# Start of the layer: pre-mix normalisation of x, hi/lo split of the first weight chunk, and the semaphore counts between ScalarE, VectorE and TensorE

A Trainium2 kernel in raw Bass, reviewed for correctness before it was run.

## The reference

~~~python
import math
import jax, jax.numpy as jnp
from jax import lax
import numpy as np
D_MODEL = 2048
BATCH = 1
SEQ = 256
DEPTH = 1
D_MIX = D_MODEL
D_ATTN = D_MIX // 2
D_SSM = D_MIX - D_ATTN
QK_HEAD_DIM = 64
V_HEAD_DIM = 2 * QK_HEAD_DIM
N_ATTN_HEADS = D_ATTN // V_HEAD_DIM
D_QK = 2 * N_ATTN_HEADS * QK_HEAD_DIM
SSM_GROUP = 16
N_SSM_GROUPS = D_SSM // SSM_GROUP
SSM_STATE = 64
D_IN = 2 * D_QK + D_ATTN + D_SSM
D_FF = ((8 * D_MODEL // 3) + 255) // 256 * 256
CONV_WIDTH = 3
N_BUCKETS = 32
MAX_DISTANCE = 128
Q_BLOCK = 128
EPS = 1e-6
DT_MIN = 1e-3
DT_MAX = 1e-1
kernel_name = "hymba_style_diffattn_s5_convffn_layer"
def rms_norm(x, g):
    xf = x.astype(jnp.float32)
    y = xf * lax.rsqrt(jnp.mean(xf * xf, axis=-1, keepdims=True) + EPS)
    return (y * g.astype(jnp.float32)).astype(x.dtype)
def t5_causal_bucket(dist):
    n = jnp.maximum(dist, 0)
    max_exact = N_BUCKETS // 2
    nf = jnp.maximum(n, 1).astype(jnp.float32)
    large = max_exact + (jnp.log(nf / max_exact) / math.log(MAX_DISTANCE / max_exact)
                         * (N_BUCKETS - max_exact)).astype(jnp.int32)
    large = jnp.minimum(large, N_BUCKETS - 1)
    return jnp.where(n < max_exact, n, large)
def diff_attention(q, k, v, rel_bias, lam_q1, lam_k1, lam_q2, lam_k2, sub_norm, lambda_init):
    B, S = q.shape[0], q.shape[1]
    H = N_ATTN_HEADS
    nb = S // Q_BLOCK
    lam = (jnp.exp(jnp.sum(lam_q1.astype(jnp.float32) * lam_k1.astype(jnp.float32)))
           - jnp.exp(jnp.sum(lam_q2.astype(jnp.float32) * lam_k2.astype(jnp.float32)))
           + lambda_init)
    k_pos = jnp.arange(S, dtype=jnp.int32)
    q_blocks = (q * (QK_HEAD_DIM ** -0.5)).reshape(B, nb, Q_BLOCK, 2 * H, QK_HEAD_DIM)
    q_blocks = q_blocks.transpose(1, 0, 2, 3, 4)
    def one_block(args):
        qb, i = args
        q_pos = i * Q_BLOCK + jnp.arange(Q_BLOCK, dtype=jnp.int32)
        dist = q_pos[:, None] - k_pos[None, :]
        bias = jnp.transpose(rel_bias[t5_causal_bucket(dist)], (2, 0, 1))
        s = jnp.einsum('bqhd,bkhd->bhqk', qb, k).astype(jnp.float32)
        s = s.reshape(B, H, 2, Q_BLOCK, S) + bias[None, :, None].astype(jnp.float32)
        s = jnp.where(dist >= 0, s, -jnp.inf)
        p = jax.nn.softmax(s, axis=-1)
        a = p[:, :, 0] - lam * p[:, :, 1]
        return jnp.einsum('bhqk,bkhd->bqhd', a.astype(v.dtype), v)
    out = lax.map(one_block, (q_blocks, jnp.arange(nb, dtype=jnp.int32)))
    out = out.transpose(1, 0, 2, 3, 4).reshape(B, S, H, V_HEAD_DIM)
    out = rms_norm(out, sub_norm) * (1.0 - lambda_init)
    return out.reshape(B, S, H * V_HEAD_DIM)
def _complex_affine_combine(e_i, e_j):
    ar_i, ai_i, br_i, bi_i = e_i
    ar_j, ai_j, br_j, bi_j = e_j
    ar = ar_j * ar_i - ai_j * ai_i
    ai = ar_j * ai_i + ai_j * ar_i
    br = ar_j * br_i - ai_j * bi_i + br_j
    bi = ar_j * bi_i + ai_j * br_i + bi_j
    return (ar, ai, br, bi)
def s5_mixer(u, a_re, a_im, log_dt, b_re, b_im, c_re, c_im, d_skip, w_glu):
    B, S = u.shape[0], u.shape[1]
    G, Hc, P = N_SSM_GROUPS, SSM_GROUP, SSM_STATE
    uf = u.astype(jnp.float32).reshape(B, S, G, Hc)
    dt = jnp.exp(log_dt.astype(jnp.float32))[:, None]
    ar = a_re.astype(jnp.float32)
    ai = a_im.astype(jnp.float32)
    mag = jnp.exp(ar * dt)
    lb_re = mag * jnp.cos(ai * dt)
    lb_im = mag * jnp.sin(ai * dt)
    den = ar * ar + ai * ai
    nr, ni = lb_re - 1.0, lb_im
    f_re = (nr * ar + ni * ai) / den
    f_im = (ni * ar - nr * ai) / den
    br = b_re.astype(jnp.float32)
    bi = b_im.astype(jnp.float32)
    bb_re = f_re[..., None] * br - f_im[..., None] * bi
    bb_im = f_re[..., None] * bi + f_im[..., None] * br
    bu_re = jnp.einsum('bsgh,gph->bsgp', uf, bb_re)
    bu_im = jnp.einsum('bsgh,gph->bsgp', uf, bb_im)
    a_seq_re = jnp.broadcast_to(lb_re, (1, S, G, P))
    a_seq_im = jnp.broadcast_to(lb_im, (1, S, G, P))
    _, _, x_re, x_im = lax.associative_scan(
        _complex_affine_combine, (a_seq_re, a_seq_im, bu_re, bu_im), axis=1)
    y = (jnp.einsum('bsgp,ghp->bsgh', x_re, c_re.astype(jnp.float32))
         - jnp.einsum('bsgp,ghp->bsgh', x_im, c_im.astype(jnp.float32))
         + d_skip.astype(jnp.float32) * uf)
    y = jax.nn.gelu(y.reshape(B, S, D_SSM)).astype(u.dtype)
    z = y @ w_glu
    return z[..., :D_SSM] * jax.nn.sigmoid(z[..., D_SSM:])
def conv_ffn(x, w_up, conv_w, conv_b, w_down):
    h = x @ w_up
    h = lax.conv_general_dilated(h, conv_w.astype(h.dtype), window_strides=(1,),
                                 padding=[(CONV_WIDTH - 1, 0)],
                                 dimension_numbers=('NWC', 'WIO', 'NWC'),
                                 feature_group_count=2 * D_FF) + conv_b
    g, val = jnp.split(h, 2, axis=-1)
    return (jax.nn.silu(g) * val) @ w_down
def setup_inputs(seed: int = 0) -> dict:
    key = jax.random.key(seed)
    ks = jax.random.split(key, 26)
    nrm = lambda k, shape, s: jax.random.normal(k, shape, jnp.float32) * s
    L, G, P, Hc = DEPTH, N_SSM_GROUPS, SSM_STATE, SSM_GROUP
    n_idx = jnp.arange(P, dtype=jnp.float32)
    return {
        "x": nrm(ks[0], (BATCH, SEQ, D_MODEL), 1.0),
        "ln_pre_mix": 1.0 + nrm(ks[1], (L, D_MODEL), 0.02),
        "ln_post_mix": 1.0 + nrm(ks[2], (L, D_MODEL), 0.02),
        "ln_pre_ffn": 1.0 + nrm(ks[3], (L, D_MODEL), 0.02),
        "ln_post_ffn": 1.0 + nrm(ks[4], (L, D_MODEL), 0.02),
        "w_in": nrm(ks[5], (L, D_MODEL, D_IN), D_MODEL ** -0.5),
        "lam_q1": nrm(ks[6], (L, QK_HEAD_DIM), 0.1),
        "lam_k1": nrm(ks[7], (L, QK_HEAD_DIM), 0.1),
        "lam_q2": nrm(ks[8], (L, QK_HEAD_DIM), 0.1),
        "lam_k2": nrm(ks[9], (L, QK_HEAD_DIM), 0.1),
        "attn_sub_norm": 1.0 + nrm(ks[10], (L, V_HEAD_DIM), 0.02),
        "rel_bias": nrm(ks[11], (N_BUCKETS, N_ATTN_HEADS), 0.5),
        "ssm_a_re": -0.5 + nrm(ks[12], (L, G, P), 0.01),
        "ssm_a_im": math.pi * n_idx + nrm(ks[13], (L, G, P), 0.01),
        "ssm_log_dt": jax.random.uniform(ks[14], (L, G), jnp.float32,
                                         math.log(DT_MIN), math.log(DT_MAX)),
        "ssm_b_re": nrm(ks[15], (L, G, P, Hc), (2 * Hc) ** -0.5),
        "ssm_b_im": nrm(ks[16], (L, G, P, Hc), (2 * Hc) ** -0.5),
        "ssm_c_re": nrm(ks[17], (L, G, Hc, P), (2 * P) ** -0.5),
        "ssm_c_im": nrm(ks[18], (L, G, Hc, P), (2 * P) ** -0.5),
        "ssm_d": nrm(ks[19], (L, G, Hc), 1.0),
        "ssm_w_glu": nrm(ks[20], (L, D_SSM, 2 * D_SSM), D_SSM ** -0.5),
        "w_out": nrm(ks[21], (L, D_MIX, D_MODEL), D_MIX ** -0.5),
        "w_up": nrm(ks[22], (L, D_MODEL, 2 * D_FF), D_MODEL ** -0.5),
        "conv_w": nrm(ks[23], (L, CONV_WIDTH, 1, 2 * D_FF), CONV_WIDTH ** -0.5),
        "conv_b": nrm(ks[24], (L, 2 * D_FF), 0.02),
        "w_down": nrm(ks[25], (L, D_FF, D_MODEL), D_FF ** -0.5),
    }
def reference(x, ln_pre_mix, ln_post_mix, ln_pre_ffn, ln_post_ffn, w_in,
              lam_q1, lam_k1, lam_q2, lam_k2, attn_sub_norm, rel_bias,
              ssm_a_re, ssm_a_im, ssm_log_dt, ssm_b_re, ssm_b_im, ssm_c_re, ssm_c_im,
              ssm_d, ssm_w_glu, w_out, w_up, conv_w, conv_b, w_down):
    B, S, _ = x.shape
    H = N_ATTN_HEADS
    for l in range(DEPTH):
        lambda_init = 0.8 - 0.6 * math.exp(-0.3 * l)
        xn = rms_norm(x, ln_pre_mix[l])
        h = xn @ w_in[l]
        q = h[..., :D_QK].reshape(B, S, 2 * H, QK_HEAD_DIM)
        k = h[..., D_QK:2 * D_QK].reshape(B, S, 2 * H, QK_HEAD_DIM)
        v = h[..., 2 * D_QK:2 * D_QK + D_ATTN].reshape(B, S, H, V_HEAD_DIM)
        u = h[..., 2 * D_QK + D_ATTN:]
        attn_out = diff_attention(q, k, v, rel_bias, lam_q1[l], lam_k1[l], lam_q2[l],
                                  lam_k2[l], attn_sub_norm[l], lambda_init)
        ssm_out = s5_mixer(u, ssm_a_re[l], ssm_a_im[l], ssm_log_dt[l], ssm_b_re[l],
                           ssm_b_im[l], ssm_c_re[l], ssm_c_im[l], ssm_d[l], ssm_w_glu[l])
        mix = jnp.concatenate([attn_out, ssm_out.astype(attn_out.dtype)], axis=-1) @ w_out[l]
        x = x + rms_norm(mix, ln_post_mix[l])
        f = conv_ffn(rms_norm(x, ln_pre_ffn[l]), w_up[l], conv_w[l], conv_b[l], w_down[l])
        x = x + rms_norm(f, ln_post_ffn[l])
    return x
_drawn_inputs = setup_inputs
def setup_inputs(seed=0):
    import zlib
    import numpy as np
    out = dict(_drawn_inputs(seed))
    spreads = {}
    factors = {'ln_post_mix': 3.376,
     'ln_pre_ffn': 3.549,
     'ln_post_ffn': 17.308,
     'lam_q1': 2.789,
     'lam_k2': 8.0,
     'attn_sub_norm': 3.286,
     'ssm_a_re': 64.0,
     'ssm_a_im': 24.144,
     'ssm_log_dt': 24.936,
     'ssm_b_re': 34.256,
     'ssm_b_im': 33.832,
     'ssm_c_re': 34.432,
     'ssm_c_im': 33.848,
     'conv_b': 3.431}
    for name, (base, spread) in spreads.items():
        noise = np.random.default_rng([zlib.crc32(name.encode()), seed]).standard_normal(out[name].shape)
        drawn = base * np.exp(spread * noise) if base else spread * noise
        out[name] = __import__('jax').numpy.asarray(drawn.astype(out[name].dtype))
    for name, factor in factors.items():
        out[name] = (out[name] * factor).astype(out[name].dtype)
    return out
~~~

## The kernel before

This version passed the check below.

Parts that the change does not touch are left out, as marked.

~~~python
import math
from contextlib import ExitStack
import concourse.bass as bass
from concourse import mybir
F32 = mybir.dt.float32
F32R = mybir.dt.float32r
ALU = mybir.AluOpType
ACT = mybir.ActivationFunctionType
AX = mybir.AxisListType
P = 128
D = 2048
T = 256
TT = T // P
KT = D // P
D_SSM = D // 2
HEADS = 8
DH = 64
G, HC, PS = 64, 16, 64
NT = G // 2
PAIRS = NT // 2
M = T // 2
UT = D_SSM // P
DFF = 5632
CH = 512
CK = 4
CHUNK = CK * CH
UNITS_FFN = DFF // CH
FT = DFF // P
EPS = 1e-6
NB = 32
BAND = T + P
LAMBDA_INIT = 0.8 - 0.6 * math.exp(-0.3 * 0)
NEG = -1e30
C_QK, C_V, C_GLU, C_OUT, C_UP, C_DOWN = 8, 24, 32, 40, 56, 144
RING = 4
SSM_STEP = 5
V_ORDER = ((0, 2), (0, 3), (1, 2), (1, 3), (0, 0), (0, 1), (1, 0), (1, 1))
OUT_ORDER = tuple(range(UT, KT)) + tuple(range(UT))
MAGIC = 1.5 * 2 ** 23
MAGIC16 = 1.5 * 2 ** 7
INV2PI = 1.0 / (2 * math.pi)
PI_A = 6.28125
PI_B = math.floor((2 * math.pi - PI_A) * 2 ** 19) / 2 ** 19
PI_C = 2 * math.pi - PI_A - PI_B
PI_IN = 3.1415925
HALF_IN = 0.49999997
# ... lines 47 to 53 left out
def build(nc, x, ln_pre_mix, ln_post_mix, ln_pre_ffn, ln_post_ffn, w_in, lam_q1, lam_k1, lam_q2, lam_k2,
          attn_sub_norm, rel_bias, ssm_a_re, ssm_a_im, ssm_log_dt, ssm_b_re, ssm_b_im, ssm_c_re, ssm_c_im,
          ssm_d, ssm_w_glu, w_out, w_up, conv_w, conv_b, w_down, bucket_onehot, out):
    band_dram = nc.dram_tensor("band_scratch", (HEADS, P, BAND), F32, kind="Internal").ap()
    with ExitStack() as ctx:
        def sb(name, shape, dt=F32):
            return ctx.enter_context(nc.sbuf_tensor(name, shape, dt))
        def sem(name):
            return ctx.enter_context(nc.semaphore(name))
# ... lines 63 to 88 left out
        ps = ctx.enter_context(nc.psum_tensor("ps", [P, 8, 512], F32))
# ... lines 90 to 97 left out
        BT = [area(8192 + 1024 * a, 1024).rearrange("p (j q) -> p j q", j=UT) for a in (0, 1)]
        CS = [area(10240 + 1024 * a, 1024).rearrange("p (i e h) -> p i e h", i=NT, e=2) for a in (0, 1)]
# ... lines 100 to 105 left out
        TMP = 12288
# ... lines 107 to 121 left out
        ph_f = [area(TMP + 1536 + 2 * M * a, 2 * M) for a in (0, 1)]
        rot_c = area(TMP + 2048, 4 * M).rearrange("p (a x) -> p a x", a=2)
        rot_s = area(TMP + 2560, 4 * M).rearrange("p (a x) -> p a x", a=2)
        scan_in = area(TMP + 3072, 4 * M).rearrange("p (a x) -> p a x", a=2)
        state = [area(TMP + 3584 + 4 * (M + 2) * a, 4 * (M + 2)).rearrange("p (a e m) -> p a e m", a=2, e=2)
                 for a in (0, 1)]
        K0T = area(TMP + 4624, 256).rearrange("p (j h) -> p j h", j=UT)
        sc = [area(TMP + 768 * a, 768).rearrange("p (s c) -> p s c", s=2) for a in (0, 1)]
        att = [area(TMP + 1536 + 384 * a, 384) for a in (0, 1)]
        attT = [area(TMP + 2304 + 384 * a, 384) for a in (0, 1)]
        gate = area(TMP + 3072, 1024).rearrange("p (m t) -> p m t", t=T)
        junk_h = area(TMP + 4096, P)
        heads_out = area(0, 2048).rearrange("p (a c) -> p a c", c=P)
        xn2 = area(0, 4096).rearrange("p (t d) -> p t d", t=TT)
        gain_ffn = area(4096, D)
        hT = area(0, FT * T).rearrange("p (k t) -> p k t", k=FT)
        ca = [area(11264 + 1024 * a, 1024).rearrange("p (m t) -> p m t", m=4) for a in (0, 1)]
        gain = area(13312, D)
        big = area(15360, D)
        pre = [area(15360 + 1024 * a, 1024).rearrange("p (m t) -> p m t", t=T) for a in (0, 1)]
        x1 = res[:, :].rearrange("p (t d) -> p t d", t=TT)
        raw_in = [sem(f"raw_in{j}") for j in range(RING)]
        hi_ready = sem("hi_ready")
        lo_ready = sem("lo_ready")
        hi_half, lo_half = sem("hi_half"), sem("lo_half")
        split_used = sem("split_used")
        pool_lo = sem("pool_lo")
        x_in = [sem("x_in0"), sem("x_in1")]
        rows_in, rows2_in, conv_in, rel_in = sem("rows_in"), sem("rows2_in"), sem("conv_in"), sem("rel_in")
        lam_in, b_in, c_in = sem("lam_in"), sem("b_in"), sem("c_in")
        band_out, band_in = sem("band_out"), sem("band_in")
        gain0_in, gain0_turned, gain0_ready = sem("gain0_in"), sem("gain0_turned"), sem("gain0_ready")
        res_in, gain1_in, gain_ffn_in, gain2_in = sem("res_in"), sem("gain1_in"), sem("gain_ffn_in"), sem("gain2_in")
        out_done = sem("out_done")
        pool_ready = sem("pool_ready")
        pool_op = sem("pool_op")
        rows_ready = sem("rows_ready")
        sq_done, std_done, rstd_done = sem("sq_done"), sem("std_done"), sem("rstd_done")
        xn_ready = sem("xn_ready")
        turn_done = sem("turn_done")
        xh_ready = sem("xh_ready")
        xs_ready = sem("xs_ready")
        tile_done = sem("tile_done")
        prep_done, prep_out = sem("prep_done"), sem("prep_out")
        par_a, par_v = sem("par_a"), sem("par_v")
        lam_v, lam_a = sem("lam_v"), sem("lam_a")
        bdiag_ready = sem("bdiag_ready")
        f2_ready = sem("f2_ready")
        bdiag2_ready = sem("bdiag2_ready")
# ... lines 171 to 220 left out
        def nth(n, t):
            return ((0, 0), (0, 1), (1, 0), (2, 0), (1, 1), (2, 1), (3, 0), (3, 1)).index((n, t)) + 1
        def turned(n, t, b):
            return 8 * n + 4 * t + b + 1
        def taken(n, t, b):
# ... lines 226 to 238 left out
        PAR = ["dt", "ad", "th", "k", "r", "rc", "ab", "mag", "cos", "sin", "phi", "phi_h", "phi_l", "lre", "nr",
# ... lines 240 to 245 left out
        RE_IM = (("re", "im", ALU.subtract), ("im", "re", ALU.add))
# ... lines 247 to 249 left out
        def _(sp):
            def load(dst, src, s):
                sp.dma_start(dst, src).then_inc(s, 16)
            def chunk(c):
                if c >= RING:
                    sp.wait_ge(lo_ready, c - RING + 1)
                dst = grid(raw, c % RING) if c < C_OUT else raw[:, c % RING, :]
                load(dst, chunk_source(c), raw_in[c % RING])
# ... lines 258 to 291 left out
            with sp.Fori(0, UNITS_FFN) as i:
                for j in range(8):
                    sp.wait_ge(lo_ready, i * 8 + (C_UP + j - RING + 1))
                    src = wup_d[:, CK * (j % 4):CK * (j % 4) + CK, bass.ds(i * CH + DFF * (j // 4), CH)]
                    sp.dma_start(grid(raw, j % RING), src).then_inc(raw_in[j % RING], 16)
            sp.wait_ge(out_gained, 2 * TT)
            sp.dma_start(gain, ln_post_ffn[0:1, :].to_broadcast([P, D])).then_inc(gain2_in, 16)
            with sp.Fori(0, FT // RING) as i:
                for j in range(RING):
                    sp.wait_ge(lo_ready, i * RING + (C_DOWN + j - RING + 1))
                    sp.dma_start(raw[:, j:j + 1, :], wdown_d[:, bass.ds(i * RING + j, 1), :])\
                        .then_inc(raw_in[j], 16)
            sp.wait_ge(out_sum, 6)
            load(out_d[0], x1[:, 0, :], out_done)
# ... lines 306 to 310 left out
        def _(pool):
# ... lines 312 to 375 left out
            for s in range(C_UP + 1, C_UP + RING):
                j = s % RING
                pool.wait_ge(hi_ready, s + 1)
                nc.gpsimd.tensor_tensor(w_lo[:, j, :], raw[:, j, :], w_hi[:, j, :].bitcast(F32), ALU.subtract)\
                    .then_inc(pool_lo, 1)
        @block.scalar
        def _(act):
            def norm(n, t, src, scratch):
                act.wait_ge(sq_done, nth(n, t) - 1)
                nc.scalar.activation(scratch, src, ACT.Square, accum_out=stat[:, n, 0, t:t + 1]).then_inc(sq_done, 1)
                act.wait_ge(sq_done, nth(n, t))
                nc.scalar.activation(stat[:, n, 1, t:t + 1], stat[:, n, 0, t:t + 1], ACT.Sqrt, bias=consts[:, 0:1],
                                     scale=1.0 / D).then_inc(std_done, 1)
            def norm_ps(n, t):
                m = n // 2 * TT + t
                if (n, t) == (1, 1):
                    act.wait_ge(split_used, C_UP)
                else:
                    act.wait_ge(tile_done, 1 if n == 1 else t + 2)
                halves = [ps[:, 4 * t + 2 * b:4 * t + 2 * b + 2, :].rearrange("p b n -> p (b n)") for b in (0, 1)]
                nc.scalar.activation(big[:, 0:D // 2], halves[0], ACT.Square, accum_out=stat[:, n, 0, t:t + 1])\
# ... lines 397 to 405 left out
                nc.scalar.activation(stat[:, n, 1, t:t + 1], stat[:, n, 3, t:t + 1], ACT.Sqrt,
                                     bias=stat[:, n, 4, t:t + 1], scale=1.0 / D).then_inc(std_done, 1)
            def take_hi(n, t, b):
                act.wait_ge(turn_done, turned(n, t, b))
                if n == 0:
                    for kk in range(4):
                        k = 4 * b + kk
                        last = nc.scalar.activation(xs[:, k, 0, P * t:P * t + P], turned_ps(0, t, b)[:, kk, :],
                                                    ACT.Identity, scale=gain_mix[:, k:k + 1])
                else:
                    last = nc.scalar.copy(group(0, t, b), turned_ps(1, t, b))
                last.then_inc(xh_ready, 1)
            def hi(c):
                act.wait_ge(raw_in[c % RING], 16 * (c // RING + 1))
                if c >= RING:
                    act.wait_ge(split_used, c - RING + 1)
                nc.scalar.copy(w_hi[:, c % RING, :], raw[:, c % RING, :]).then_inc(hi_ready, 1)
            def prep(n):
                act.wait_ge(prep_done, n + 1)
                return ps[:, 4 + n % 4, :]
            act.wait_ge(pool_ready, 4)
            nc.scalar.activation(warm[:, :], consts[:, 0:1], ACT.Sqrt).then_inc(par_a, 1)
            act.wait_ge(gain0_turned, 1)
            nc.scalar.copy(gain_mix[:, :], ps[:, 7, 0:KT]).then_inc(gain0_ready, 1)
            for t in range(TT):
                act.wait_ge(x_in[t], 16)
                norm(0, t, x_nat[:, t, :], junk)
            act.wait_ge(gain0_ready, 1)
            take_hi(0, 0, 0)
            act.wait_ge(raw_in[0], 16)
            nc.scalar.copy(w_hi[:, 0, 0:CHUNK // 2], raw[:, 0, 0:CHUNK // 2]).then_inc(hi_half, 1)
            take_hi(0, 1, 0)
            nc.scalar.copy(w_hi[:, 0, CHUNK // 2:], raw[:, 0, CHUNK // 2:]).then_inc(hi_ready, 1)
            for b in range(1, 4):
                take_hi(0, 0, b)
                take_hi(0, 1, b)
                hi(b)
            nc.scalar.copy(prm[:, :], prep(0)[:, 0:3 * NT]).then_inc(prep_out, 1)
            act.wait_ge(prep_out, 1)
            nc.scalar.activation(par("dt"), log_dt, ACT.Exp).then_inc(par_a, 1)
            hi(4)
            act.wait_ge(par_v, 1)
            nc.scalar.activation(par("mag"), par("ad"), ACT.Exp).then_inc(par_a, 1)
            act.wait_ge(lam_v, 2)
            nc.scalar.activation(lams[:, 2:4], lams[:, 0:2], ACT.Exp).then_inc(lam_a, 1)
            act.wait_ge(par_v, 9)
            nc.scalar.activation(par("sin"), par("rc"), ACT.Sin).then_inc(par_a, 1)
            nc.scalar.activation(par("cos"), par("ab"), ACT.Sin, bias=consts[:, 1:2], scale=-1.0).then_inc(par_a, 1)
            nc.scalar.copy(prm2[:, :], prep(1)[:, 0:UT + 1]).then_inc(prep_out, 1)
            nc.scalar.copy(conv[:, :, :], prep(2)[:, 0:8 * FT].rearrange("p (c k) -> p c k", c=4)).then_inc(prep_out, 1)
            nc.scalar.copy(bandrow, prep(3)[0:HEADS, 0:BAND]).then_inc(prep_out, 1)
            act.wait_ge(prep_out, 4)
            act.dma_start(band_dram, bandrow.unsqueeze(1).to_broadcast([HEADS, P, BAND])).then_inc(band_out, 16)
            for a in (0, 1):
                for q in (0, 1):
                    src = prep(4 + 2 * a + q).rearrange("p (i e h) -> p i e h", e=2, h=HC)
                    for e in (0, 1):
# ... lines 463 to 468 left out
            def take_u(u):
                act.wait_ge(split_used, 4 * (u + 1))
                nc.scalar.copy(uT[:, 4 * u:4 * u + 4, :], acc_all(u)).then_inc(acc_out, 1)
            take_u(0)
            hi(8)
            nc.scalar.copy(lam_col[:, :], prep(8)[:, 0:1]).then_inc(prep_out, 1)
            act.wait_ge(band_out, 16)
            for n, dst in ((9, BT[0]), (11, BT[1]), (14, BT2[0]), (16, BT2[1])):
# ... lines 477 to 479 left out
                if n == 11:
                    nc.scalar.copy(K0T, prep(13)[:, 0:256].rearrange("p (j h) -> p j h", j=UT)).then_inc(prep_out, 1)
                    hi(9)
            hi(10)
# ... lines 484 to 493 left out
            def take_qk(u):
                act.wait_ge(split_used, C_QK + 4 * (u + 1))
                dst = (qT if u < 2 else kT)[:, 4 * (u % 2):4 * (u % 2) + 4, :]
                nc.scalar.copy(dst, acc_all(u)).then_inc(acc_out, 1)
            def take_v(half):
                act.wait_ge(split_used, C_V + 6 + 2 * half)
                nc.scalar.copy(v[:, :, CH * half:CH * half + CH], ps[:, 2 * half:2 * half + 2, :])\
                    .then_inc(acc_out, 1)
# ... lines 502 to 519 left out
            act.wait_ge(gelu_done, 1)
            act.wait_ge(split_used, C_V + 4)
            nc.scalar.copy(xs[:, UT:KT, 0, :], uT).then_inc(glu_hi, 1)
            hi(C_GLU + 1)
            take_v(0)
            def take_attT(h):
                act.wait_ge(att_turned, h + 1)
                if h >= 2:
                    act.wait_ge(av_done, h - 1)
                nc.scalar.copy(attT[h % 2], ps[:, 6, 0:384]).then_inc(attT_ready, 1)
            def take_head(h):
                act.wait_ge(av_done, h + 1)
# ... lines 532 to 548 left out
            for c in range(HEADS):
# ... lines 550 to 553 left out
                if c == HEADS - 1:
                    act.wait_ge(z_ready, 1)
                    act.wait_ge(split_used, C_GLU + HEADS - 1)
                    nc.scalar.copy(xs[:, UT:UT + 4, 0, :], zT[:, 0:4, :]).then_inc(z_hi, 1)
                if c % 2:
                    u = c // 2
                    act.wait_ge(split_used, C_GLU + c + 1)
                    if u < 2:
                        nc.scalar.copy(zT[:, 4 * u:4 * u + 4, :], acc_all(u)).then_inc(acc_out, 1)
                    else:
                        if u == 3:
# ... lines 565 to 571 left out
            act.wait_ge(z_ready, 2)
            nc.scalar.copy(xs[:, UT + 4:KT, 0, :], zT[:, 4:8, :]).then_inc(z_hi, 1)
            for b in range(4):
                act.wait_ge(ho_turned, b + 1)
# ... lines 576 to 601 left out
            def hi_loop(j, s, loads):
                act.wait_ge(raw_in[j], loads)
                act.wait_ge(split_used, s)
                nc.scalar.copy(w_hi[:, j, :], raw[:, j, :]).then_inc(hi_ready, 1)
            def first_tap(i, a):
                act.wait_ge(split_used, i * 8 + (C_UP + 4 * a + 4))
                if a == 0:
                    act.wait_ge(h_ready, i + 1)
# ... lines 610 to 620 left out
            def unit(i, last):
# ... lines 622 to 624 left out
                for j in range(RING):
                    hi_loop(j, i * 8 + (C_UP + RING + j + 1), i * 32 + 16 * (C_UP // RING + 3))
                    if last and j == 0:
                        nc.scalar.copy(xs[:, 0:RING, 0, :], hT[:, 0:RING, :]).then_inc(hs_hi, RING)
                first_tap(i, 1)
                act.wait_ge(taps_done, i * 16 + 9)
# ... lines 631 to 635 left out
            def hidden_hi(j, k):
                nc.scalar.copy(xs[:, j:j + 1, 0, :], hT[:, k, :]).then_inc(hs_hi, 1)
            act.wait_ge(h_ready, UNITS_FFN + 1)
            with act.Fori(0, FT // RING - 1) as i:
# ... lines 640 to 645 left out
        def _(dve):
            V = nc.vector
            def rstd(n, t):
                dve.wait_ge(std_done, nth(n, t))
                V.reciprocal(stat[:, n, 2, t:t + 1], stat[:, n, 1, t:t + 1]).then_inc(rstd_done, 1)
                dve.wait_ge(rstd_done, nth(n, t))
            def take_lo(n, t, b):
                dve.wait_ge(xh_ready, taken(n, t, b))
                if n == 0:
                    for kk in range(4):
                        k = 4 * b + kk
                        cols = slice(P * t, P * t + P)
                        last = V.scalar_tensor_tensor(xs[:, k, 1, cols], turned_ps(0, t, b)[:, kk, :],
                                                      gain_mix[:, k:k + 1], xs[:, k, 0, cols].bitcast(F32),
                                                      ALU.mult, ALU.subtract)
                else:
                    last = V.tensor_tensor(group(1, t, b), turned_ps(1, t, b), group(0, t, b).bitcast(F32),
                                           ALU.subtract)
                last.then_inc(xs_ready, 1)
            def lo(c):
                j = c % RING
                dve.wait_ge(hi_ready, c + 1)
                V.tensor_tensor(w_lo[:, j, :], raw[:, j, :], w_hi[:, j, :].bitcast(F32), ALU.subtract)\
                    .then_inc(lo_ready, 1)
            for t in range(TT):
                rstd(0, t)
                for b in range(4):
                    cols = slice(CH * b, CH * b + CH)
                    V.tensor_scalar(x_nat[:, t, cols], x_nat[:, t, cols], stat[:, 0, 2, t:t + 1], None, ALU.mult)\
                        .then_inc(xn_ready, 1)
            dve.wait_ge(gain0_ready, 1)
            take_lo(0, 0, 0)
            for half, hi_sem, lo_sem in ((slice(0, CHUNK // 2), hi_half, lo_half),
                                         (slice(CHUNK // 2, CHUNK), hi_ready, lo_ready)):
                dve.wait_ge(hi_sem, 1)
                V.tensor_tensor(w_lo[:, 0, half], raw[:, 0, half], w_hi[:, 0, half].bitcast(F32), ALU.subtract)\
                    .then_inc(lo_sem, 1)
                if lo_sem is lo_half:
                    take_lo(0, 1, 0)
            dve.wait_ge(rows_in, 16 * 3)
            V.tensor_copy(rows[64:96, :].rearrange("p (e q) -> p e q", e=2),
                          ldt2[64:96, :].unsqueeze(2).to_broadcast([32, 2, PS])).then_inc(rows_ready, 1)
            for b in range(1, 4):
                take_lo(0, 0, b)
                take_lo(0, 1, b)
                lo(b)
            lv = Tally(lam_v)
            dve.wait_ge(lam_in, 16 * 4)
            for n in (0, 1):
                if n:
                    dve.wait_ge(lam_v, 1)
                lv.add(V.tensor_tensor_reduce(out=lamj[:, :], in0=lamt[0:1, 2 * n, :], in1=lamt[0:1, 2 * n + 1, :],
                                              scale=1.0, scalar=0.0, op0=ALU.mult, op1=ALU.add,
                                              accum_out=lams[0:1, n:n + 1]))
            pv = Tally(par_v)
            def step(ins):
                dve.wait_ge(par_v, pv.add(ins))
            dve.wait_ge(par_a, 2)
            step(V.tensor_tensor(par("ad"), a_re, par("dt"), ALU.mult))
            step(V.tensor_tensor(par("th"), a_im, par("dt"), ALU.mult))
            step(V.tensor_scalar(par("k"), par("th"), INV2PI, MAGIC, ALU.mult, ALU.add))
            step(V.tensor_scalar(par("k"), par("k"), MAGIC, None, ALU.subtract))
            for n, part in enumerate((PI_A, PI_B, PI_C)):
# ... lines 709 to 771 left out
            dve.wait_ge(cs2_step, 2)
            V.tensor_tensor(CS2[1], CS2[1], prod, ALU.subtract).then_inc(cs2_ready[1], 1)
            for c in range(C_QK, C_QK + 3):
                lo(c)
# ... lines 776 to 825 left out
            dve.wait_ge(glu_hi, 1)
            V.tensor_tensor(xs[:, UT:KT, 1, :], uT, xs[:, UT:KT, 0, :].bitcast(F32), ALU.subtract).then_inc(glu_in, 1)
            so = Tally(sm_op)
            TILES = ((0, slice(0, P)), (1, slice(P, P + T)))
            dve.wait_ge(band_in, 32)
            dve.wait_ge(prep_out, 9)
            def biased(h):
# ... lines 833 to 840 left out
                dve.wait_ge(sm_op, so.n)
                V.tensor_scalar(st[:, 1, :, :], st[:, 0, :, :], -1.0, None, ALU.mult).then_inc(neg_ready, 1)
            def difference(h):
                e, st = sc[h % 2], sm[:, h % 2]
# ... lines 845 to 861 left out
            def gated_lo(u):
                dve.wait_ge(z_hi, u + 1)
                V.tensor_tensor(xs[:, UT + 4 * u:UT + 4 * u + 4, 1, :], zT[:, 4 * u:4 * u + 4, :],
                                xs[:, UT + 4 * u:UT + 4 * u + 4, 0, :].bitcast(F32), ALU.subtract).then_inc(z_in, 1)
            biased(0)
            lo(C_GLU + 1)
# ... lines 868 to 885 left out
            for b in range(4):
                dve.wait_ge(ho_hi, b + 1)
                V.scalar_tensor_tensor(xs[:, 2 * b:2 * b + 2, 1, :], ps[:, 4 + b, :].rearrange("p (m t) -> p m t", t=T),
                                       gain_o[:, 0:1], xs[:, 2 * b:2 * b + 2, 0, :].bitcast(F32),
                                       ALU.mult, ALU.subtract).then_inc(ho_in, 1)
            gated_lo(1)
            for s in range(C_OUT + RING, C_UP):
                lo(s)
            def gain_out(n, t):
                if (n, t) == (1, 1):
                    dve.wait_ge(split_used, C_UP)
                else:
                    dve.wait_ge(tile_done, 1 if n == 1 else t + 2)
                m = n // 2 * TT + t
                for b in (1, 0):
# ... lines 901 to 905 left out
                dve.wait_ge(out_gained, 2 * m + 2)
            def add_out(n, t, cols):
                V.scalar_tensor_tensor(x1[:, t, cols], xn2[:, t, cols], stat[:, n, 2, t:t + 1], x1[:, t, cols],
                                       ALU.mult, ALU.add).then_inc(out_sum, 1)
            def pre_ffn(t, b):
                cols = slice(CH * b, CH * b + CH)
                V.scalar_tensor_tensor(xn2[:, t, cols], x1[:, t, cols], stat[:, 2, 2, t:t + 1], gain_ffn[:, cols],
                                       ALU.mult, ALU.mult).then_inc(xn_ready, 1)
            dve.wait_ge(res_in, 32)
            dve.wait_ge(gain1_in, 16)
# ... lines 916 to 930 left out
            dve.wait_ge(sq_done, nth(2, 1))
            V.tensor_reduce(stat[:, 2, 0, 1:2], sq4[:, :], AX.X, ALU.add).then_inc(sq4_sum, 1)
            take_lo(1, 0, 2)
            rstd(2, 1)
# ... lines 935 to 946 left out
            def lo_loop(j, s):
                dve.wait_ge(hi_ready, s)
                V.tensor_tensor(w_lo[:, j, :], raw[:, j, :], w_hi[:, j, :].bitcast(F32), ALU.subtract)\
                    .then_inc(lo_ready, 1)
            def merge(i, a):
                for b in (0, 1):
# ... lines 953 to 973 left out
            def unit(i, last):
# ... lines 975 to 978 left out
                for j in range(RING):
                    lo_loop(j, i * 8 + (C_UP + 2 * RING + j + 1))
                    if last and j == 0:
                        dve.wait_ge(hs_hi, RING)
                        V.tensor_tensor(xs[:, 0:RING, 1, :], hT[:, 0:RING, :], xs[:, 0:RING, 0, :].bitcast(F32),
                                        ALU.subtract).then_inc(hs_ready, RING)
                merge(i, 1)
                older_taps(i, 1)
                dve.wait_ge(taps_done, i * 16 + 17)
                dve.wait_ge(silu_done, i + 1)
                V.tensor_tensor(hT[:, bass.ds(i * 4, 4), :], ca[0], ca[1], ALU.mult).then_inc(h_ready, 1)
            with dve.Fori(0, UNITS_FFN - 1) as i:
                unit(i, False)
            unit(UNITS_FFN - 1, True)
            with dve.Fori(0, FT // RING - 1) as i:
                for j in range(RING):
                    lo_loop(j, i * RING + (C_DOWN + RING + j + 1))
                    hidden_lo(j, bass.ds(i * RING + (RING + j), 1), i * RING + (RING + j + 1))
            dve.wait_ge(gain2_in, 16)
            gain_out(3, 0)
            rstd(3, 0)
            add_out(3, 0, slice(0, D))
            gain_out(3, 1)
            rstd(3, 1)
            for q in range(4):
                add_out(3, 1, slice(CH * q, CH * q + CH))
        @block.tensor
        def _(pe):
            mm = nc.tensor.matmul
            def turn(n, t, src):
                for b in range(4):
                    pe.wait_ge(xn_ready, turned(n, t, b))
                    for kk in range(4):
                        last = nc.tensor.transpose(turned_ps(n, t, b)[:, kk, :],
                                                   src[:, t, P * (4 * b + kk):P * (4 * b + kk) + P], ident[:, :])
                    last.then_inc(turn_done, 1)
            def channels_chunk(j, unit, k0, first, last_chunk, act_k0, kks=range(CK)):
                hi_w, lo_w = grid(w_hi, j), grid(w_lo, j)
                for kk in kks:
                    start, stop = first and kk == 0, last_chunk and kk == CK - 1
                    x_hi, x_lo = xs[:, act_k0 + k0 + kk, 0, :], xs[:, act_k0 + k0 + kk, 1, :]
                    for m in range(4):
                        w = slice(P * m, P * m + P)
                        dst = acc(unit, m)
                        mm(dst, hi_w[:, kk, w], x_hi, start=start and m % 2 == 0, stop=False, skip_group_check=True)
                        mm(dst, hi_w[:, kk, w], x_lo, start=False, stop=False, skip_group_check=True)
                        last = mm(dst, lo_w[:, kk, w], x_hi, start=False, stop=stop, skip_group_check=True)
                return last
            def tokens_tile(j, k, t, start, stop, n_free=None):
                x_hi, x_lo = xs[:, k, 0, P * t:P * t + P], xs[:, k, 1, P * t:P * t + P]
                for stat_op, ring, first, end in ((x_hi, w_hi, True, False), (x_hi, w_lo, False, False),
                                                  (x_lo, w_hi, False, True)):
                    for n in range(4):
                        if first and n == 2 and n_free:
                            n_free()
                        last = mm(ps[:, 4 * t + n, :], stat_op, ring[:, j, CH * n:CH * n + CH],
                                  start=start and first, stop=stop and end)
                return last
            def v_step(n, kk):
                half, quarter = V_ORDER[n]
                j = (C_V + n) % RING
                hi_w, lo_w = grid(w_hi, j)[:, kk, :], grid(w_lo, j)[:, kk, :]
                k = CK * quarter + kk
                start, stop = quarter == 2 and kk == 0, quarter == 1 and kk == CK - 1
                for t in range(TT):
                    x_hi, x_lo = xs[:, k, 0, P * t:P * t + P], xs[:, k, 1, P * t:P * t + P]
                    dst = ps[:, 2 * half + t, :]
                    mm(dst, x_hi, hi_w, start=start, stop=False, skip_group_check=True)
                    mm(dst, x_hi, lo_w, start=False, stop=False, skip_group_check=True)
                    last = mm(dst, x_lo, hi_w, start=False, stop=stop, skip_group_check=True)
                return last
            pe.wait_ge(pool_ready, 5)
            pe.wait_ge(gain0_in, 16)
            nc.tensor.transpose(ps[:, 7, 0:KT], gain_rows[:, :], ident[0:KT, 0:KT]).then_inc(gain0_turned, 1)
            pe.wait_ge(gain0_ready, 1)
            for t in range(TT):
                turn(0, t, x_nat)
            def u_chunk(c):
                pe.wait_ge(xs_ready, taken(0, 1, min(c, 3)))
                if c == 0:
                    pe.wait_ge(lo_half, 1)
                    channels_chunk(0, 0, 0, True, False, 0, (0, 1))
                    pe.wait_ge(lo_ready, 1)
                    channels_chunk(0, 0, 0, False, False, 0, (2, 3)).then_inc(split_used, 1)
                    return
                pe.wait_ge(lo_ready, c + 1)
                channels_chunk(c % RING, c // 4, CK * (c % 4), c % 4 == 0, c % 4 == 3, 0).then_inc(split_used, 1)
            u_chunk(0)
            u_chunk(1)
            pe.wait_ge(rows_in, 16 * 3)
            pe.wait_ge(rows_ready, 1)
            pe.wait_ge(xs_ready, taken(0, 0, 2))
            nc.tensor.transpose(ps[:, 4, 0:3 * NT], rows[0:3 * NT, :], ident[0:3 * NT, 0:3 * NT])\
                .then_inc(prep_done, 1)
            u_chunk(2)
            pe.wait_ge(xs_ready, taken(0, 1, 3))
            pe.wait_ge(rows2_in, 32)
            nc.tensor.transpose(ps[:, 5, 0:UT + 1], rows2[0:UT + 1, :], ident[0:UT + 1, 0:UT + 1])\
                .then_inc(prep_done, 1)
            pe.wait_ge(conv_in, 32)
            for n in range(4):
                last = nc.tensor.transpose(ps[:, 6, 2 * FT * n:2 * FT * n + 2 * FT], rows_conv[0:2 * FT, n, :],
                                           ident[0:2 * FT, 0:2 * FT])
            last.then_inc(prep_done, 1)
            pe.wait_ge(pool_ready, 11)
            pe.wait_ge(rel_in, 32)
            mm(ps[0:HEADS, 7, 0:BAND], relb, onehot, start=True, stop=True).then_inc(prep_done, 1)
            u_chunk(3)
            pe.wait_ge(c_in, 64)
# ... lines 1088 to 1097 left out
            pe.wait_ge(prep_out, 5)
            mm(ps[:, 4, 0:1], ones[:, :], lams[:, 5:6], start=True, stop=True).then_inc(prep_done, 1)
            def turn_b(n0, diag):
                for n in range(n0, n0 + 4):
# ... lines 1102 to 1160 left out
            def qkv_chunk(c, s0):
                pe.wait_ge(lo_ready, c + 1)
                if c < C_V:
                    unit, quarter = divmod(c - C_QK, 4)
# ... lines 1165 to 1168 left out
                for kk in range(CK):
# ... lines 1170 to 1180 left out
                    else:
                        last = v_step(c - C_V, kk)
                last.then_inc(split_used, 1)
            for c in range(C_QK, C_V + 6):
                qkv_chunk(c, CK * (c - C_QK))
# ... lines 1186 to 1219 left out
            for c in range(HEADS):
# ... lines 1221 to 1224 left out
                if half == 0 and unit >= 2:
                    pe.wait_ge(acc_out, 8 + unit - 1)
                pe.wait_ge(lo_ready, C_GLU + c + 1)
                channels_chunk((C_GLU + c) % RING, unit, CK * half, half == 0, half == 1, UT).then_inc(split_used, 1)
                att_v(c)
            def out_tile(n, t, n_free=None):
                return tokens_tile((C_OUT + n) % RING, OUT_ORDER[n], t, n == 0, n == KT - 1, n_free)
            pe.wait_ge(z_in, 1)
            pe.wait_ge(acc_out, 11)
            for n in range(RING):
                pe.wait_ge(lo_ready, C_OUT + n + 1)
                if n == RING - 1:
                    pe.wait_ge(ho_ready, 1)
                    for b in range(4):
# ... lines 1239 to 1242 left out
                        last.then_inc(ho_turned, 1)
                out_tile(n, 0, (lambda: pe.wait_ge(acc_out, 12)) if n == 0 else None)
            pe.wait_ge(ho_in, 4)
            for n in range(RING):
                out_tile(n, 1).then_inc(split_used, 1)
            pe.wait_ge(z_in, 2)
            for n in range(RING, KT - RING):
                pe.wait_ge(lo_ready, C_OUT + n + 1)
                out_tile(n, 0)
                out_tile(n, 1).then_inc(split_used, 1)
            for n in range(KT - RING, KT):
                pe.wait_ge(lo_ready, C_OUT + n + 1)
                last = out_tile(n, 0)
            last.then_inc(tile_done, 1)
            for n in range(KT - RING, KT):
                out_tile(n, 1).then_inc(split_used, 1)
            for t in range(TT):
                turn(1, t, xn2)
            def up_chunk(q, half):
                hi_w, lo_w = grid(w_hi, q), grid(w_lo, q)
                for kk in range(CK):
                    k, start, stop = CK * q + kk, q == 0 and kk == 0, q == 3 and kk == CK - 1
                    for m in range(4):
# ... lines 1266 to 1268 left out
                        last = mm(ps[:, 4 * half + m, 0:T], lo_w[:, kk, w], xs[:, k, 0, :], start=False, stop=stop,
                                  skip_group_check=True)
                last.then_inc(split_used, 1)
            for q in range(4):
                pe.wait_ge(xs_ready, turned(1, 1, q))
                if q == 0:
                    pe.wait_ge(lo_ready, C_UP + 1)
                else:
                    pe.wait_ge(pool_lo, q)
                up_chunk(q, 0)
            for q in range(4):
                pe.wait_ge(lo_ready, C_UP + 4 + q + 1)
                up_chunk(q, 1)
            with pe.Fori(1, UNITS_FFN) as i:
                for half in (0, 1):
                    pe.wait_ge(merged, i * 4 + (2 * half - 2))
                    for q in range(4):
                        pe.wait_ge(lo_ready, i * 8 + (C_UP + 4 * half + q + 1))
                        up_chunk(q, half)
            def down_ready(i, j):
# ... lines 1289 to 1310 left out
_INS = ['x', 'ln_pre_mix', 'ln_post_mix', 'ln_pre_ffn', 'ln_post_ffn', 'w_in', 'lam_q1', 'lam_k1', 'lam_q2', 'lam_k2',
# ... lines 1312 to 1326 left out
def kernel(**inputs):
# ... lines 1328 to 1335 left out
    for name, a in given.items():
        arrays[f"in_{name}_dram"] = a
        args.append(nc.dram_tensor(f"in_{name}_dram", a.shape, _mybir.dt.from_np(a.dtype), kind="ExternalInput").ap())
    args.append(nc.dram_tensor("out_0_dram", (1, T, D), F32, kind="ExternalOutput").ap())
# ... lines 1340 to 1343 left out
~~~

## The change

The opening of the kernel is simplified. Each 128-token half of x is now scaled by its rstd in one full-width VectorE instruction instead of four. The first weight chunk is split into its hi and lo parts by `hi(0)` and `lo(0)`, the same helpers as the next chunks. The two half-chunk semaphores and the special case in `u_chunk` go away, and TensorE's waits on `xn_ready` are renumbered for two increments in the first norm instead of eight.

~~~diff
--- before.py
+++ after.py
@@ -142,9 +142,8 @@
         x1 = res[:, :].rearrange("p (t d) -> p t d", t=TT)
         raw_in = [sem(f"raw_in{j}") for j in range(RING)]
         hi_ready = sem("hi_ready")
         lo_ready = sem("lo_ready")
-        hi_half, lo_half = sem("hi_half"), sem("lo_half")
         split_used = sem("split_used")
         pool_lo = sem("pool_lo")
         x_in = [sem("x_in0"), sem("x_in1")]
         rows_in, rows2_in, conv_in, rel_in = sem("rows_in"), sem("rows2_in"), sem("conv_in"), sem("rel_in")
@@ -431,12 +430,10 @@
                 act.wait_ge(x_in[t], 16)
                 norm(0, t, x_nat[:, t, :], junk)
             act.wait_ge(gain0_ready, 1)
             take_hi(0, 0, 0)
-            act.wait_ge(raw_in[0], 16)
-            nc.scalar.copy(w_hi[:, 0, 0:CHUNK // 2], raw[:, 0, 0:CHUNK // 2]).then_inc(hi_half, 1)
+            hi(0)
             take_hi(0, 1, 0)
-            nc.scalar.copy(w_hi[:, 0, CHUNK // 2:], raw[:, 0, CHUNK // 2:]).then_inc(hi_ready, 1)
             for b in range(1, 4):
                 take_hi(0, 0, b)
                 take_hi(0, 1, b)
                 hi(b)
@@ -668,21 +665,14 @@
                 V.tensor_tensor(w_lo[:, j, :], raw[:, j, :], w_hi[:, j, :].bitcast(F32), ALU.subtract)\
                     .then_inc(lo_ready, 1)
             for t in range(TT):
                 rstd(0, t)
-                for b in range(4):
-                    cols = slice(CH * b, CH * b + CH)
-                    V.tensor_scalar(x_nat[:, t, cols], x_nat[:, t, cols], stat[:, 0, 2, t:t + 1], None, ALU.mult)\
-                        .then_inc(xn_ready, 1)
+                V.tensor_scalar(x_nat[:, t, :], x_nat[:, t, :], stat[:, 0, 2, t:t + 1], None, ALU.mult)\
+                    .then_inc(xn_ready, 1)
             dve.wait_ge(gain0_ready, 1)
             take_lo(0, 0, 0)
-            for half, hi_sem, lo_sem in ((slice(0, CHUNK // 2), hi_half, lo_half),
-                                         (slice(CHUNK // 2, CHUNK), hi_ready, lo_ready)):
-                dve.wait_ge(hi_sem, 1)
-                V.tensor_tensor(w_lo[:, 0, half], raw[:, 0, half], w_hi[:, 0, half].bitcast(F32), ALU.subtract)\
-                    .then_inc(lo_sem, 1)
-                if lo_sem is lo_half:
-                    take_lo(0, 1, 0)
+            lo(0)
+            take_lo(0, 1, 0)
             dve.wait_ge(rows_in, 16 * 3)
             V.tensor_copy(rows[64:96, :].rearrange("p (e q) -> p e q", e=2),
                           ldt2[64:96, :].unsqueeze(2).to_broadcast([32, 2, PS])).then_inc(rows_ready, 1)
             for b in range(1, 4):
@@ -1006,9 +996,9 @@
         def _(pe):
             mm = nc.tensor.matmul
             def turn(n, t, src):
                 for b in range(4):
-                    pe.wait_ge(xn_ready, turned(n, t, b))
+                    pe.wait_ge(xn_ready, t + 1 if n == 0 else TT + 4 * t + b + 1)
                     for kk in range(4):
                         last = nc.tensor.transpose(turned_ps(n, t, b)[:, kk, :],
                                                    src[:, t, P * (4 * b + kk):P * (4 * b + kk) + P], ident[:, :])
                     last.then_inc(turn_done, 1)
@@ -1054,14 +1044,8 @@
             for t in range(TT):
                 turn(0, t, x_nat)
             def u_chunk(c):
                 pe.wait_ge(xs_ready, taken(0, 1, min(c, 3)))
-                if c == 0:
-                    pe.wait_ge(lo_half, 1)
-                    channels_chunk(0, 0, 0, True, False, 0, (0, 1))
-                    pe.wait_ge(lo_ready, 1)
-                    channels_chunk(0, 0, 0, False, False, 0, (2, 3)).then_inc(split_used, 1)
-                    return
                 pe.wait_ge(lo_ready, c + 1)
                 channels_chunk(c % RING, c // 4, CK * (c % 4), c % 4 == 0, c % 4 == 3, 0).then_inc(split_used, 1)
             u_chunk(0)
             u_chunk(1)
~~~

## The check

The check is the build for the chip, then a run in the instruction-level simulator with its race detector on. The run must end, and the outputs must be finite and agree with the reference within bounds. The ways it can end:

A. it passes
B. a data race: two accesses to the same memory (SBUF, PSUM or DRAM) that nothing orders, a PSUM bank conflict among them
C. a semaphore race: a wait that different increments can meet, or an increment or clear that is not ordered with a wait and can change what the wait sees
D. deadlock or hang: instructions wait on each other for ever, whether the build finds the cycle, the simulator stops, or the run times out
E. NaN or inf turns up in an output or on the way
F. wrong values: finite, but they differ from the reference by more than the check allows
G. a read of memory that was never written or still holds another tile's data, or an access out of bounds
H. the build refuses the kernel: no space, an operand or instruction that the hardware rules do not allow, or a check of the builder such as low-precision accumulation
I. the chip stops the program with an error

## The review, before the run

**`xn_ready` counts (highest risk).**
- In the first norm VectorE now increments once per `t`, so the semaphore reaches 1 and then 2.
- `turn(0, t, x_nat)` waits for `t + 1`, so all four column blocks of half `t` wait for the single instruction that writes the whole of `x_nat[:, t, :]`.
- In the second norm `pre_ffn(t, b)` still adds one per block. The old wait was 8 + 4t + b + 1; the new one is `TT + 4 * t + b + 1`. The base falls by 6, exactly the increments removed, so the waits run 3..10.
- Only VectorE increments the semaphore, in program order, so no wait can be met by a foreign increment.
- `turned()` still numbers `turn_done`, which still gets one increment per block, and the `xs_ready` wait before `up_chunk`. Neither count changes.
- A wait on `xn_ready` in an omitted line that still expected 8 would stall. The natural guard for reuse of `x_nat` is its reader's `turn_done` or something later, so this is unlikely. It is still the place that deserves the least trust.

**`x_nat` in place.**
- ScalarE's Square reads `x_nat[:, t, :]`. The Sqrt waits `sq_done`, and VectorE waits `std_done` in `rstd`, so the overwrite follows the read.
- The reciprocal's result is guarded by `dve.wait_ge(rstd_done, nth(n, t))` before it is used as a pointer scalar.
- Input and output are the same addresses. The Trainium skill's "VectorE: DVE Perf Modes" describes trouble in the two-port mode for partial overlap only.

**Chunk 0 hi/lo.**
- `hi(0)` waits `raw_in[0]` for 16 and adds one to `hi_ready`. `lo(0)` waits `hi_ready` for 1 and adds one to `lo_ready`. Before, only the second half incremented each of these, so every later count (`c + 1`, `c - RING + 1`, the loop bases) stands.
- SP's reload of raw slot 0 waits `lo_ready` for 1. That implies VectorE's read and, through `hi_ready`, ScalarE's read.
- `lo(0)` now comes before `take_lo(0, 1, 0)`, so `lo_ready` at 1 no longer implies that take. `u_chunk(0)` waits separately on `xs_ready` for `taken(0, 1, 0)`, so nothing is lost.

**PSUM.**
- The prep transposes write bank 4 after `taken(0, 0, 2)`, which fits one bank per (t, b) laid out as 2b + t. Unit 0 then accumulates in banks 0 and 1.
- `xs_ready` at 2 means VectorE has taken both banks. VectorE had waited `xh_ready`, so ScalarE is done with them too.
- The gain transpose in bank 7 is copied out before `gain0_ready`, which TensorE awaits before any turn.
- Bank 4 is still guarded by `taken(0, 0, 2)`.

**Accumulation.** The two calls with `kks` (0, 1) and (2, 3) become one with the default `range(CK)`. `first` is true for c = 0, so `start` still falls only on kk = 0 with even m, and the order of matmuls is the same. The values are identical.

**Deadlock.**
- ScalarE runs `take_hi(0,0,0)`, `hi(0)`, `take_hi(0,1,0)`. VectorE runs `take_lo(0,0,0)`, `lo(0)`, `take_lo(0,1,0)`.
- Each VectorE step needs only the ScalarE step before it.
- ScalarE needs `turn_done` from turns that depend only on the scaling and `gain0_ready`, plus a DMA on an empty ring slot.
- TensorE finishes all turns before `u_chunk(0)`, so there is no cycle.

**Leftovers and build.** No shown line still names `hi_half` or `lo_half`. `hi` and `lo` are defined before their new uses. The wider `tensor_scalar` is [128, 2048] fp32 in SBUF, a legal shape. Scale and operands are unchanged, so the numerics are too.

Chances: A 0.92, B 0.02, C 0.01, D 0.03, E 0.003, F 0.01, G 0.004, H 0.002, I 0.001.

Forecast: A

## The result

The version passed the check.

## Why

The run passed. The explanation comes from the lines printed above.

**`xn_ready` in the first norm.** VectorE now adds one per `t`, through `V.tensor_scalar(x_nat[:, t, :], ...)`, so the count goes to 1 and then 2. TensorE waits `t + 1 if n == 0`. Any of the four blocks of half `t` may start once that one instruction is complete, and the instruction writes every column those blocks read.

Suppose the old `turned(n, t, b)` had been left in `turn`. VectorE's two increments come first. In TensorE's order, block (0, 0, 2) then waits for 3, and the next increments come from `pre_ffn`, much later in VectorE's order. TensorE would wait for VectorE. ScalarE's `take_hi(0, 1, 0)` would wait for TensorE's fifth `turn_done`, and VectorE's `take_lo(0, 1, 0)` would wait for ScalarE. That is a deadlock (not run).

**`xn_ready` in the second norm.** `pre_ffn` adds one per (t, b), so eight increments follow the first two. The waits `TT + 4 * t + b + 1` run from 3 to 10 and match them. With the old base the first block would wait for 9, while the first half's four `pre_ffn` increments bring the count to 6. The second half's increments need `rstd(2, 1)`, which in VectorE's order comes after `take_lo(1, 0, 2)`, and that take needs TensorE to have turned the third block: a deadlock. With a base of 0 the early waits would already be met, and a transpose could read `xn2` before it is written (neither run).

**Chunk 0.** `hi(0)` waits `raw_in[0]` and adds one to `hi_ready`. `lo(0)` waits `hi_ready` for 1 and adds one to `lo_ready`. The old code also added one to each, from the second half only. So SP's `sp.wait_ge(lo_ready, c - RING + 1)`, TensorE's `c + 1` waits and the loop bases keep their meaning. Had the old second-half copy stayed beside `hi(0)`, `hi_ready` would run one ahead, and a later `lo`, such as `lo(1)`, could read `w_hi` before its chunk was copied (not run).

**Reuse of slot 0.** `u_chunk(0)` now adds to `split_used` on its only matmul group. Before, only the second of its two groups did. `hi(4)` waits `split_used` for 1, so `w_hi` slot 0 is not overwritten while chunk 0 is in use. `lo(4)` follows `hi(4)` through `hi_ready`.

**Swapped order of `lo(0)` and `take_lo(0, 1, 0)`.** The `lo_ready` count no longer covers that take, but `u_chunk(0)` also waits `pe.wait_ge(xs_ready, taken(0, 1, min(c, 3)))`. Without that wait the matmul could read the second half of `xs` too early.

**Accumulation.** One call with `range(CK)` issues the same matmuls in the same order as the two calls with (0, 1) and (2, 3). `start` is still true only at kk = 0 with even `m`.

**What is not settled.** The definitions of `taken`, `turned_ps` and `acc`, and the calls to `pre_ffn`, lie in lines left out, so the bank layout is inferred. The pass shows that in the checked run no wait in those lines hung or raced because of the new count. It does not show whether the version is faster or slower.

## On a chip

The wider in-place scaling of `x_nat` may run in VectorE's two-port mode, where the Trainium skill's "VectorE: DVE Perf Modes" measured wrong results for an output that partly overlaps its input; here the two coincide exactly, a case that page does not measure. Nothing above shows a run on a chip, so the pass leaves that and the real timing between engines open.

## The review in hindsight

The forecast was right. The step that decided it was the count of `xn_ready`: "The base falls by 6, exactly the increments removed, so the waits run 3..10." It was followed by the check that `hi_ready` and `lo_ready` still rise by one for chunk 0. The review also saw that moving `lo(0)` ahead of `take_lo(0, 1, 0)` weakens what `lo_ready` implies, and it found the separate `xs_ready` wait that covers this.

There are two small gaps. It did not trace `split_used`, although the old `u_chunk` branch that raised it was deleted. The general line ends in `.then_inc(split_used, 1)`, and `hi` waits on that count before it reuses a `w_hi` slot, so one glance closes the point. It also said flatly that unit 0 accumulates in banks 0 and 1, while `acc` is defined in lines left out. The start flags on even `m` suggest two accumulators to a bank, but they do not say which banks.

## What to carry to other kernels

When several increments are merged into one, recount every wait on that semaphore, including later phases that build on the total; here the second phase's base had to fall from 8 to 2. When a special first case is folded into a general helper, check that each semaphore it raised and that something still waits on rises by the same amount, and only after all the work it stands for. When two steps change places, ask what a wait on the one used to imply about the other, and look for a separate wait that still says so.
